# Ordering of the differential-attention query buffer and swapped keys on the Vector and Tensor engines

A Trainium2 kernel in raw Bass, reviewed for correctness before it was run.

## The reference

~~~python
import jax, jax.numpy as jnp
from jax import lax
import numpy as np
D_MODEL = 1024
BATCH = 1
SEQ = 256
DEPTH = 2
N_A_LAYERS = DEPTH // 2
N_B_LAYERS = DEPTH - N_A_LAYERS
NSA_HEADS = 16
NSA_HEAD_DIM = D_MODEL // NSA_HEADS
NSA_KV_GROUPS = 2
NSA_HEADS_PER_GROUP = NSA_HEADS // NSA_KV_GROUPS
NSA_KV_WIDTH = NSA_KV_GROUPS * NSA_HEAD_DIM
NSA_GATE_WIDTH = 3 * NSA_HEADS
NSA_IN_WIDTH = D_MODEL + 6 * NSA_KV_WIDTH + NSA_GATE_WIDTH
CMP_BLOCK = 32
CMP_STRIDE = 16
CMP_MLP_HIDDEN = 128
SLC_BLOCK = 64
SLC_TOPK = 16
WINDOW = 512
NSA_Q_BLOCK = 64
FORCE_BONUS = 1000.0
DIFF_HEADS = 8
DIFF_HEAD_DIM = D_MODEL // (2 * DIFF_HEADS)
DIFF_V_DIM = 2 * DIFF_HEAD_DIM
DIFF_Q_BLOCK = 128
ROPE_THETA = 500000.0
ROPE_FRACTION = 4
D_FF = 2816
DEEPNORM_ALPHA = (2 * DEPTH) ** 0.25
DEEPNORM_BETA = (8 * DEPTH) ** -0.25
NORM_EPS = 1e-5
NEG = -1e30
kernel_name = 'yoco_nsa_diffattn_macaron_deepnorm'
def partial_rope(x, positions):
    d = x.shape[-1]
    r = d // ROPE_FRACTION
    half = r // 2
    inv = ROPE_THETA ** (-jnp.arange(half, dtype=jnp.float32) * 2.0 / r)
    ang = positions.astype(jnp.float32)[:, None] * inv[None, :]
    cos = jnp.cos(ang)[:, None, :].astype(x.dtype)
    sin = jnp.sin(ang)[:, None, :].astype(x.dtype)
    x1 = x[..., :half]
    x2 = x[..., half:r]
    return jnp.concatenate([x1 * cos - x2 * sin, x1 * sin + x2 * cos, x[..., r:]], axis=-1)
def layer_norm(x, g, b):
    xf = x.astype(jnp.float32)
    mu = jnp.mean(xf, axis=-1, keepdims=True)
    var = jnp.mean(jnp.square(xf - mu), axis=-1, keepdims=True)
    return ((xf - mu) * lax.rsqrt(var + NORM_EPS) * g + b).astype(x.dtype)
def rms_norm(x, g):
    xf = x.astype(jnp.float32)
    return (xf * lax.rsqrt(jnp.mean(jnp.square(xf), axis=-1, keepdims=True) + NORM_EPS) * g).astype(x.dtype)
def post_norm(x, f, g, b):
    return layer_norm(DEEPNORM_ALPHA * x + f, g, b)
def swiglu(x, w_gate, w_up, w_down):
    return (jax.nn.silu(x @ w_gate) * (x @ w_up)) @ w_down
def compress(k, pos_emb, w1, b1, w2):
    B, S, G, Dh = k.shape
    n_c = (S - CMP_BLOCK) // CMP_STRIDE + 1
    idx = np.arange(n_c)[:, None] * CMP_STRIDE + np.arange(CMP_BLOCK)[None, :]
    blocks = k[:, idx] + pos_emb[:, None, :]
    blocks = jnp.swapaxes(blocks, 2, 3).reshape(B, n_c, G, CMP_BLOCK * Dh)
    return jax.nn.gelu(blocks @ w1 + b1) @ w2
def cmp_to_slc_matrix(n_c, n_sel):
    c0 = np.arange(n_c)[:, None] * CMP_STRIDE
    s0 = np.arange(n_sel)[None, :] * SLC_BLOCK
    ov = np.minimum(c0 + CMP_BLOCK, s0 + SLC_BLOCK) - np.maximum(c0, s0)
    return (np.clip(ov, 0, None) / CMP_BLOCK).astype(np.float32)
def nsa_mixer(x, w_in, pos_k, w1_k, b1_k, w2_k, pos_v, w1_v, b1_v, w2_v, w_out, positions):
    B, S, _ = x.shape
    H, G, Hg, Dh = NSA_HEADS, NSA_KV_GROUPS, NSA_HEADS_PER_GROUP, NSA_HEAD_DIM
    QB = NSA_Q_BLOCK
    proj = x @ w_in
    cuts = [int(c) for c in np.cumsum([D_MODEL] + [NSA_KV_WIDTH] * 6)]
    q, kc, vc, ks, vs, kw, vw, gates = jnp.split(proj, cuts, axis=-1)
    q = q.reshape(B, S, H, Dh) * (Dh ** -0.5)
    q_rot = partial_rope(q, positions)
    kv = lambda t: t.reshape(B, S, G, Dh)
    k_cmp = compress(kv(kc), pos_k, w1_k, b1_k, w2_k)
    v_cmp = compress(kv(vc), pos_v, w1_v, b1_v, w2_v)
    n_c = k_cmp.shape[1]
    n_sel = S // SLC_BLOCK
    k_blocks = partial_rope(kv(ks), positions).reshape(B, n_sel, SLC_BLOCK, G, Dh).transpose(0, 3, 1, 2, 4)
    v_blocks = kv(vs).reshape(B, n_sel, SLC_BLOCK, G, Dh).transpose(0, 3, 1, 2, 4)
    pad = ((0, 0), (WINDOW, 0), (0, 0), (0, 0))
    kw_pad = jnp.pad(partial_rope(kv(kw), positions), pad)
    vw_pad = jnp.pad(kv(vw), pad)
    cmp_end = jnp.asarray(np.arange(n_c) * CMP_STRIDE + CMP_BLOCK - 1)
    overlap = jnp.asarray(cmp_to_slc_matrix(n_c, n_sel))
    k_top = min(SLC_TOPK, n_sel)
    nqb = S // QB
    bi = jnp.arange(B)[:, None, None, None]
    gi = jnp.arange(G)[None, None, :, None]
    blk = jnp.arange(n_sel)
    def to_blocks(t):
        return jnp.moveaxis(t.reshape(B, nqb, QB, G, Hg, Dh), 1, 0)
    def step(args):
        qc, qr, i = args
        t = i * QB + jnp.arange(QB)
        vis = cmp_end[None, :] <= t[:, None]
        s = jnp.einsum('bqghd,bcgd->bqghc', qc, k_cmp).astype(jnp.float32)
        s = jnp.where(vis[None, :, None, None, :], s, NEG)
        p_cmp = jax.nn.softmax(s, axis=-1) * jnp.any(vis, axis=-1)[None, :, None, None, None]
        o_cmp = jnp.einsum('bqghc,bcgd->bqghd', p_cmp.astype(v_cmp.dtype), v_cmp)
        cur = t // SLC_BLOCK
        imp = jnp.einsum('bqghc,cn->bqgn', p_cmp, overlap)
        forced = (blk[None] == 0) | (blk[None] == cur[:, None]) | (blk[None] == cur[:, None] - 1)
        valid = blk[None] <= cur[:, None]
        imp = jnp.where(valid[None, :, None, :], imp + jnp.where(forced, FORCE_BONUS, 0.0)[None, :, None, :], NEG)
        _, sel = lax.top_k(imp, k_top)
        k_sel = k_blocks[bi, gi, sel]
        v_sel = v_blocks[bi, gi, sel]
        key_pos = sel[..., None] * SLC_BLOCK + jnp.arange(SLC_BLOCK)
        ok = key_pos <= t[None, :, None, None, None]
        s = jnp.einsum('bqghd,bqgnkd->bqghnk', qr, k_sel).astype(jnp.float32)
        s = jnp.where(ok[:, :, :, None], s, NEG)
        p = jax.nn.softmax(s.reshape(s.shape[:4] + (-1,)), axis=-1).reshape(s.shape)
        o_slc = jnp.einsum('bqghnk,bqgnkd->bqghd', p.astype(v_sel.dtype), v_sel)
        start = i * QB
        k_win = lax.dynamic_slice_in_dim(kw_pad, start, QB + WINDOW, axis=1)
        v_win = lax.dynamic_slice_in_dim(vw_pad, start, QB + WINDOW, axis=1)
        kpos = start - WINDOW + jnp.arange(QB + WINDOW)
        okw = (kpos[None] <= t[:, None]) & (kpos[None] > t[:, None] - WINDOW) & (kpos[None] >= 0)
        s = jnp.einsum('bqghd,bkgd->bqghk', qr, k_win).astype(jnp.float32)
        s = jnp.where(okw[None, :, None, None, :], s, NEG)
        p = jax.nn.softmax(s, axis=-1)
        o_win = jnp.einsum('bqghk,bkgd->bqghd', p.astype(v_win.dtype), v_win)
        return o_cmp, o_slc, o_win
    outs = lax.map(step, (to_blocks(q), to_blocks(q_rot), jnp.arange(nqb)))
    o_cmp, o_slc, o_win = [jnp.moveaxis(o, 0, 1).reshape(B, S, H, Dh) for o in outs]
    g = jax.nn.sigmoid(gates.reshape(B, S, 3, H))[..., None]
    o = g[:, :, 0] * o_cmp + g[:, :, 1] * o_slc + g[:, :, 2] * o_win
    return o.reshape(B, S, D_MODEL) @ w_out
def shared_kv(x, w_kv, positions):
    B, S, _ = x.shape
    k, v = jnp.split(x @ w_kv, [D_MODEL], axis=-1)
    k = k.reshape(B, S, 2, DIFF_HEADS, DIFF_HEAD_DIM)
    k1 = partial_rope(k[:, :, 0], positions)
    k2 = partial_rope(k[:, :, 1], positions)
    return k1, k2, v.reshape(B, S, DIFF_HEADS, DIFF_V_DIM)
def diff_mixer(x, k1, k2, v, w_q, lq1, lk1, lq2, lk2, subln_g, w_out, positions, lambda_init):
    B, S, _ = x.shape
    H, Dh, QB = DIFF_HEADS, DIFF_HEAD_DIM, DIFF_Q_BLOCK
    q = (x @ w_q).reshape(B, S, 2, H, Dh) * (Dh ** -0.5)
    q1 = partial_rope(q[:, :, 0], positions)
    q2 = partial_rope(q[:, :, 1], positions)
    lam = (jnp.exp(jnp.sum(lq1.astype(jnp.float32) * lk1.astype(jnp.float32)))
           - jnp.exp(jnp.sum(lq2.astype(jnp.float32) * lk2.astype(jnp.float32))) + lambda_init)
    nqb = S // QB
    to_blocks = lambda t: jnp.moveaxis(t.reshape(B, nqb, QB, H, Dh), 1, 0)
    kpos = jnp.arange(S)
    def step(args):
        q1b, q2b, i = args
        t = i * QB + jnp.arange(QB)
        mask = (kpos[None, :] <= t[:, None])[None, None]
        def attn_map(qb, k):
            s = jnp.einsum('bqhd,bkhd->bhqk', qb, k).astype(jnp.float32)
            return jax.nn.softmax(jnp.where(mask, s, NEG), axis=-1)
        a = attn_map(q1b, k1) - lam * attn_map(q2b, k2)
        return jnp.einsum('bhqk,bkhe->bqhe', a.astype(v.dtype), v)
    o = lax.map(step, (to_blocks(q1), to_blocks(q2), jnp.arange(nqb)))
    o = jnp.moveaxis(o, 0, 1).reshape(B, S, H, DIFF_V_DIM)
    o = rms_norm(o, subln_g) * (1.0 - lambda_init)
    return o.reshape(B, S, D_MODEL) @ w_out
def setup_inputs(seed: int = 0) -> dict:
    key = jax.random.key(seed)
    ks = jax.random.split(key, 32)
    f32 = jnp.float32
    nrm = lambda k, shape, scale: jax.random.normal(k, shape, f32) * scale
    D, F, Dh = D_MODEL, D_FF, NSA_HEAD_DIM
    L_flat = CMP_BLOCK * Dh
    return {
        'x': nrm(ks[0], (BATCH, SEQ, D), 1.0),
        'ffn1_w_gate': nrm(ks[1], (DEPTH, D, F), D ** -0.5),
        'ffn1_w_up': nrm(ks[2], (DEPTH, D, F), D ** -0.5),
        'ffn1_w_down': nrm(ks[3], (DEPTH, F, D), F ** -0.5 * DEEPNORM_BETA),
        'ffn2_w_gate': nrm(ks[4], (DEPTH, D, F), D ** -0.5),
        'ffn2_w_up': nrm(ks[5], (DEPTH, D, F), D ** -0.5),
        'ffn2_w_down': nrm(ks[6], (DEPTH, F, D), F ** -0.5 * DEEPNORM_BETA),
        'ln_g': 1.0 + nrm(ks[7], (DEPTH, 3, D), 0.02),
        'ln_b': nrm(ks[8], (DEPTH, 3, D), 0.02),
        'a_w_in': nrm(ks[9], (N_A_LAYERS, D, NSA_IN_WIDTH), D ** -0.5),
        'a_cmp_pos_k': nrm(ks[10], (N_A_LAYERS, CMP_BLOCK, Dh), 0.02),
        'a_cmp_w1_k': nrm(ks[11], (N_A_LAYERS, L_flat, CMP_MLP_HIDDEN), L_flat ** -0.5),
        'a_cmp_b1_k': nrm(ks[12], (N_A_LAYERS, CMP_MLP_HIDDEN), 0.02),
        'a_cmp_w2_k': nrm(ks[13], (N_A_LAYERS, CMP_MLP_HIDDEN, Dh), CMP_MLP_HIDDEN ** -0.5),
        'a_cmp_pos_v': nrm(ks[14], (N_A_LAYERS, CMP_BLOCK, Dh), 0.02),
        'a_cmp_w1_v': nrm(ks[15], (N_A_LAYERS, L_flat, CMP_MLP_HIDDEN), L_flat ** -0.5),
        'a_cmp_b1_v': nrm(ks[16], (N_A_LAYERS, CMP_MLP_HIDDEN), 0.02),
        'a_cmp_w2_v': nrm(ks[17], (N_A_LAYERS, CMP_MLP_HIDDEN, Dh), CMP_MLP_HIDDEN ** -0.5),
        'a_w_out': nrm(ks[18], (N_A_LAYERS, D, D), D ** -0.5 * DEEPNORM_BETA),
        'b_w_kv_shared': nrm(ks[19], (D, 2 * D), D ** -0.5),
        'b_w_q': nrm(ks[20], (N_B_LAYERS, D, D), D ** -0.5),
        'b_lambda_q1': nrm(ks[21], (N_B_LAYERS, DIFF_HEAD_DIM), 0.1),
        'b_lambda_k1': nrm(ks[22], (N_B_LAYERS, DIFF_HEAD_DIM), 0.1),
        'b_lambda_q2': nrm(ks[23], (N_B_LAYERS, DIFF_HEAD_DIM), 0.1),
        'b_lambda_k2': nrm(ks[24], (N_B_LAYERS, DIFF_HEAD_DIM), 0.1),
        'b_subln_g': 1.0 + nrm(ks[25], (N_B_LAYERS, DIFF_V_DIM), 0.02),
        'b_w_out': nrm(ks[26], (N_B_LAYERS, D, D), D ** -0.5 * DEEPNORM_BETA),
    }
def reference(x, ffn1_w_gate, ffn1_w_up, ffn1_w_down, ffn2_w_gate, ffn2_w_up, ffn2_w_down,
              ln_g, ln_b, a_w_in, a_cmp_pos_k, a_cmp_w1_k, a_cmp_b1_k, a_cmp_w2_k,
              a_cmp_pos_v, a_cmp_w1_v, a_cmp_b1_v, a_cmp_w2_v, a_w_out,
              b_w_kv_shared, b_w_q, b_lambda_q1, b_lambda_k1, b_lambda_q2, b_lambda_k2,
              b_subln_g, b_w_out):
    S = x.shape[1]
    positions = jnp.arange(S)
    k1 = k2 = v = None
    for layer in range(DEPTH):
        x = post_norm(x, 0.5 * swiglu(x, ffn1_w_gate[layer], ffn1_w_up[layer], ffn1_w_down[layer]),
                      ln_g[layer, 0], ln_b[layer, 0])
        if layer < N_A_LAYERS:
            mix = nsa_mixer(x, a_w_in[layer], a_cmp_pos_k[layer], a_cmp_w1_k[layer], a_cmp_b1_k[layer],
                            a_cmp_w2_k[layer], a_cmp_pos_v[layer], a_cmp_w1_v[layer], a_cmp_b1_v[layer],
                            a_cmp_w2_v[layer], a_w_out[layer], positions)
        else:
            j = layer - N_A_LAYERS
            lambda_init = 0.8 - 0.6 * float(np.exp(-0.3 * layer))
            mix = diff_mixer(x, k1, k2, v, b_w_q[j], b_lambda_q1[j], b_lambda_k1[j], b_lambda_q2[j],
                             b_lambda_k2[j], b_subln_g[j], b_w_out[j], positions, lambda_init)
        x = post_norm(x, mix, ln_g[layer, 1], ln_b[layer, 1])
        x = post_norm(x, 0.5 * swiglu(x, ffn2_w_gate[layer], ffn2_w_up[layer], ffn2_w_down[layer]),
                      ln_g[layer, 2], ln_b[layer, 2])
        if layer == N_A_LAYERS - 1:
            k1, k2, v = shared_kv(x, b_w_kv_shared, positions)
    return x
_drawn_inputs = setup_inputs
def setup_inputs(seed=0):
    import zlib
    import numpy as np
    out = dict(_drawn_inputs(seed))
    spreads = {}
    factors = {'a_cmp_pos_k': 23.298,
     'a_cmp_w1_k': 2.775,
     'a_cmp_b1_k': 64.0,
     'a_cmp_w2_k': 2.895,
     'a_cmp_pos_v': 8.0,
     'a_cmp_b1_v': 8.0,
     'b_lambda_q1': 8.0,
     'b_lambda_k1': 8.0,
     'b_subln_g': 27.523}
    for name, (base, spread) in spreads.items():
        noise = np.random.default_rng([zlib.crc32(name.encode()), seed]).standard_normal(out[name].shape)
        drawn = base * np.exp(spread * noise) if base else spread * noise
        out[name] = __import__('jax').numpy.asarray(drawn.astype(out[name].dtype))
    for name, factor in factors.items():
        out[name] = (out[name] * factor).astype(out[name].dtype)
    return out
~~~

## The kernel before

This version failed with a data race:

~~~text
RaceCondition: Single-core race (core 0)
WRITE(k_nat) without proper synchronization with prior op READ(k_nat) which is DVE instruction #384, but this WRITE is only synchronized with DVE instructions through #382.
Prior Instruction I-2285 : DVE TensorTensor wait:S[beside_hi]>=5 out=[dt.float32r@dqs_set+64:[[4096, 128], [128, 16], [1, 64]]] in=[dt.float32@k_nat_set:[[2048, 128], [1, 1024]], dt.float32@dqs_set:[[4096, 128], [128, 16], [1, 64]]] op=AluOpType.subtract  update:S[beside_ready]++1
Current Instruction I-2289 : DVE TensorScalarPtr wait:S[tile0_full]>=27 out=[dt.float32@k_nat_set:[[2048, 128], [1, 1024]]] in=[dt.float32@acc_set:[[2048, 128], [1, 1024]], 0.125] op0=AluOpType.mult reverse0=False op1=AluOpType.bypass reverse1=False apply_transpose=False is_tensor_scalar_addr=False is_scalar_tensor_tensor=False is_tensor_tensor_scan=False negate_second_output=False  update:S[acc_free]++1
~~~

Parts that the change does not touch are left out, as marked.

~~~python
from contextlib import ExitStack
import concourse.bass as bass
from concourse import mybir
F32 = mybir.dt.float32
F32R = mybir.dt.float32r
BF16 = mybir.dt.bfloat16
ALU = mybir.AluOpType
ACT = mybir.ActivationFunctionType
AX = mybir.AxisListType
P = 128
SEQ, D, FF, DEPTH = 256, 1024, 2816, 2
TOKS = SEQ // P
KT = D // P
FT = FF // P
NSA_HEADS, NSA_GROUPS, DH = 16, 2, 64
CMP_BLOCK, CMP_STRIDE, HID = 32, 16, 128
N_CMP = (SEQ - CMP_BLOCK) // CMP_STRIDE + 1
SLC_BLOCK, SLC_TOPK, WINDOW = 64, 16, 512
DIFF_HEADS, DIFF_V = 8, 128
ROT = DH // 4
KV_COLS = 6 * NSA_GROUPS * DH + 3 * NSA_HEADS
ALPHA = (2 * DEPTH) ** 0.25
EPS = 1e-5
NEG = -1e30
LAMBDA_INIT = 0.8 - 0.6 * 0.7408182206817179
assert SEQ // SLC_BLOCK <= SLC_TOPK and SEQ <= WINDOW
assert TOKS == 2 and KT == 8
C_COS, C_SIN, C_CMP, C_ANY, C_HEAD, C_COLS = 0, 32, 64, 96, 98, 106
KC, VC, KS, VS, KW, VW, GT = 0, 128, 256, 384, 512, 640, 768
SLOTS = 4
UNIT = 2048
G_FULL = FF // 512
HALF = FF - 512 * G_FULL
UNITS_GU = 4 * G_FULL + 2
UNITS_DOWN = FT // 2
UNITS_FFN = UNITS_GU + UNITS_DOWN
DOWN_GROUPS = [[0, 1, 2], [3, 4, 5, 6], [7, 8, 9, 10]]
assert HALF == 256 and DOWN_GROUPS[-1][-1] == UNITS_DOWN - 1
STAGES = ["ffn0", "nsa_in", "nsa_out", "ffn1", "kv", "ffn2", "diff_q", "diff_out", "ffn3"]
STAGE_UNITS = {"nsa_in": 8, "nsa_out": 4, "kv": 8, "diff_q": 4, "diff_out": 4}
STAGE_UNITS.update({f"ffn{i}": UNITS_FFN for i in range(4)})
NORM_OF = {"ffn0": 0, "nsa_out": 1, "ffn1": 2, "ffn2": 3, "diff_out": 4, "ffn3": 5}
# ... lines 43 to 52 left out
NSA_JOBS, NSA_TURNS = attention_jobs(NSA_HEADS // 2)
DIFF_JOBS, DIFF_TURNS = attention_jobs(DIFF_HEADS // 2)
NSA_UNIT_STEPS, DIFF_UNIT_STEPS = (10, 13, 16, 19), (4, 6, 8, 10)
LATE_PARTS = {1: (0, 1), 2: (2,), 3: (3,)}
# ... lines 57 to 63 left out
def count_events():
# ... lines 65 to 82 left out
    for stage in STAGES:
# ... lines 84 to 86 left out
        if stage == "nsa_in":
            turn.extend([("kc", 0), ("kc", 1)])
            pair("q", 0)
            turn.extend([("kr", 0), ("kr", 1), ("ks", 0), ("ks", 1)])
            four("qr", "nsa", 0)
            for i, _, tr, pv in job_steps(NSA_JOBS):
# ... lines 93 to 103 left out
        if stage == "diff_q":
            for name in ("kr", "ks"):
                for tok in range(TOKS):
                    four(name, "diff", tok)
            four("qr", "diff", 0)
            for i, _, tr, pv in job_steps(DIFF_JOBS):
                if tr:
                    turn.append(("p", "diff", i - 2))
                for part in LATE_PARTS.get(i, ()):
                    turn.append(("qr", "diff", 1, part))
                if ends_turn(DIFF_JOBS, pv, 2):
                    pair("x", "diff_o", 0)
# ... lines 116 to 121 left out
UNIT_OF, FILL_OF, TURN_OF, SPLIT_OF = count_events()
# ... lines 123 to 129 left out
N_UNITS = UNIT_OF["ffn3"] + UNITS_FFN
# ... lines 131 to 140 left out
def build_program(nc, x_in, const, squares_in, w_gates, w_ups, w_downs, ln_g, ln_b, w_in, w_out_a, cmp_pos, cmp_w1, cmp_b1,
                  cmp_w2, w_kv, w_q, lambdas, subln_g, w_out_b, out):
    with ExitStack() as ctx:
        def sb(name, shape, dt=F32, scope=ctx):
            return scope.enter_context(nc.sbuf_tensor(name, shape, dt))
        def sem(name):
            return ctx.enter_context(nc.semaphore(name))
# ... lines 148 to 223 left out
        acc = ctx.enter_context(nc.psum_tensor("acc", [P, 4, 512], F32))
        trb = ctx.enter_context(nc.psum_tensor("trb", [P, 2, 512], F32))
        aux = ctx.enter_context(nc.psum_tensor("aux", [P, 2, 512], F32))
# ... lines 227 to 242 left out
        beside_hi = sem("beside_hi")
        beside_ready = sem("beside_ready")
        k_dup = sem("k_dup")
        x_ready = sem("x_ready")
# ... lines 247 to 341 left out
        def _(pool):
# ... lines 343 to 352 left out
            def load_norm(k):
                if k:
                    pool.wait_ge(x_ready, 2 * k)
                if k in (1, 4):
                    kind, jobs = ("nsa", NSA_JOBS) if k == 1 else ("diff", DIFF_JOBS)
                    pool.wait_ge(tr_full, TURN_OF["p", kind, len(jobs) - 1] + 1)
                for j, w in enumerate((ln_g, ln_b)):
# ... lines 360 to 424 left out
        def _(act):
# ... lines 426 to 529 left out
            for j in range(2):
                copy_turned(("ks", j), nks[:, 1, j].rearrange("p g (t c) -> p (g t) c", c=P))
            act.wait_ge(acc_free, FILL_OF["nsa_in", 0, 1] + 1)
            for tok in range(TOKS):
# ... lines 534 to 574 left out
            for part in range(4):
                copy_heads(("kr", "diff"), 0, part, dks[:, 0])
            split_beside(6)
            for part in range(4):
                copy_heads(("kr", "diff"), 1, part, dks[:, 0])
            for part in range(4):
                copy_heads(("qr", "diff"), 0, part, dqs)
            for i, sc, tr, pv in job_steps(DIFF_JOBS):
                if tr:
                    copy_p("diff", i - 2, dpt)
                for part in LATE_PARTS.get(i, ()):
                    copy_heads(("qr", "diff"), 1, part, dqs)
                if sc:
                    exps("diff", DIFF_JOBS, i, len(NSA_JOBS))
                if i == 0:
                    split_beside(7)
# ... lines 591 to 602 left out
        def _(dve):
# ... lines 604 to 625 left out
            def split_beside(k):
# ... lines 627 to 632 left out
                else:
                    ins = dve.tensor_tensor(lo, src, hi.bitcast(F32), ALU.subtract)
                ins.then_inc(beside_ready, 1)
            def copy_turned(name, dst, k=4):
                t = TURN_OF[name]
# ... lines 638 to 747 left out
                        for a in range(2):
                            ins = dve.tensor_tensor(
                                blk[rr, b, 8 * a:8 * a + 8, g * N_CMP:(g + 1) * N_CMP],
                                lanes[:, a:a + N_CMP, :, r].rearrange("p c l -> p l c"),
                                bc(pos_sb[rr, b, 8 * a:8 * a + 8].unsqueeze(2), DH, 8, N_CMP), ALU.add)
                ins.then_inc(tr_free[t % 2], 1)
            def queries_out(tok):
                filled(dve, "nsa_in", 1, tok)
                dve.tensor_scalar(nq[:, tok, :], acc[:, 2 * tok:2 * tok + 2].rearrange("p a c -> p (a c)"),
                                  DH ** -0.5, None, ALU.mult).then_inc(acc_free, 1)
            def copy_queries(tok):
                for part in range(2):
                    copy_turned(("q", tok, part), nqt[:, 4 * part:4 * part + 4, tok * P:(tok + 1) * P])
            queries_out(0)
            copy_queries(0)
            dve.wait_ge(hid_ready, 2)
            for g in range(NSA_GROUPS):
                ins = dve.tensor_copy(hid_rep[:, g, :, 0:N_CMP],
                                      bc(hid[:, 1:2, g * N_CMP:(g + 1) * N_CMP], P, 8, N_CMP))
            ins.then_inc(cmp_ready, 1)
            dve.wait_ge(cmp_full, 1)
            for r in range(2):
                rr = slice(r * DH, (r + 1) * DH)
                ins = dve.tensor_copy(kcb[rr, :, r, 0:N_CMP],
                                      aux[rr, 0, 64:64 + 2 * N_CMP].rearrange("p (g c) -> p g c", g=2))
            ins.then_inc(cmp_ready, 1)
            dve.wait_ge(cmp_full, 2)
            heads8 = cst[:, C_HEAD:C_HEAD + 8].unsqueeze(2)
            for g in range(NSA_GROUPS):
                ins = dve.tensor_tensor(vcb[:, g], bc(aux[:, 1, 64 + g * DH:64 + (g + 1) * DH].unsqueeze(1), P, 8, DH),
                                        bc(heads8, P, 8, DH), ALU.mult)
            ins.then_inc(cmp_ready, 1)
            split_beside(2)
            dve.wait_ge(gate_exp, 1)
            gates = gate[:].rearrange("p t c -> p (t c)")
            link(dve.tensor_scalar(gates, gates, 1.0, None, ALU.add))
            dve.reciprocal(gates, gates)
            queries_out(1)
            def compressed_shift(tok):
                dve.wait_ge(cs_full, tok + 1)
                dve.tensor_tensor(cs[:, tok], aux[:, tok, 0:256].rearrange("p (h c) -> p h c", c=16),
                                  bc(cmp_mask[:, tok:tok + 1, :], P, NSA_HEADS, 16), ALU.add).then_inc(cs_copied, 1)
                dve.wait_ge(cs_copied, tok + 1)
                link(dve.tensor_reduce(cmax[:, tok, :], cs[:, tok], AX.X, ALU.max))
                dve.tensor_tensor(cs[:, tok], cs[:, tok], bc(cmax[:, tok, :].unsqueeze(2), P, NSA_HEADS, 16),
                                  ALU.subtract).then_inc(cs_shifted, 1)
            def compressed_share(tok):
                dve.wait_ge(cexp_done, tok + 1)
                link(dve.tensor_reduce(csum[:, tok, :], cs[:, tok], AX.X, ALU.add))
                link(dve.reciprocal(csum[:, tok, :], csum[:, tok, :]))
                link(dve.scalar_tensor_tensor(csum[:, tok, :], csum[:, tok, :], cst[:, C_ANY + tok:C_ANY + tok + 1],
                                              gate[:, tok, 0:NSA_HEADS], ALU.mult, ALU.mult))
            def nsa_mix(turn):
                tok, g = NSA_TURNS[turn]
                h0 = g * 8
                heads = slice(h0, h0 + 8)
                dve.wait_ge(exp_done, jobs_through(NSA_JOBS, turn))
                link(dve.reciprocal(share[:, :, 0:8], sums[:, tok, :, heads]))
                link(dve.tensor_tensor(share[:, :, 0:8], share[:, :, 0:8],
                                       gate[:, tok, NSA_HEADS:].rearrange("p (m h) -> p m h", m=2)[:, :, heads],
                                       ALU.mult))
                dve.wait_ge(turn_full, turn + 1)
                o = nq[:, tok, h0 * DH:(h0 + 8) * DH].rearrange("p (h d) -> p h d", d=DH)
                dst = [o] + [b.rearrange("p (h d) -> p h d", d=DH) for b in branch]
                parts = [(aux[:, 1], csum[:, tok, heads]), (acc[:, 2], share[:, 0, 0:8]), (acc[:, 3], share[:, 1, 0:8])]
                for to, (bank, f) in zip(dst, parts):
                    ins = dve.tensor_tensor(to, bank.rearrange("p (h d) -> p h d", d=DH),
                                            bc(f.unsqueeze(2), P, 8, DH), ALU.mult)
                ins.then_inc(turn_read, 1)
                dve.wait_ge(turn_read, turn + 1)
                link(dve.tensor_tensor(o, o, dst[1], ALU.add))
                dve.tensor_tensor(o, o, dst[2], ALU.add).then_inc(turn_mixed, 1)
            compressed_shift(0)
            for i, sc, tr, pv in job_steps(NSA_JOBS):
                if sc:
                    maxima(NSA_JOBS, i, 0)
                if i == 0:
                    copy_queries(1)
                if i == 1:
                    compressed_shift(1)
                if i == 2:
                    split_beside(3)
                    for tok in range(TOKS):
                        compressed_share(tok)
                if i in NSA_UNIT_STEPS:
                    k = NSA_UNIT_STEPS.index(i)
                    split_units(n0 + 8 + k, n0 + 9 + k)
                if pv >= 0 and NSA_JOBS[pv][3]:
                    nsa_mix(NSA_JOBS[pv][0])
                if ends_turn(NSA_JOBS, pv, 2):
                    x_low("nsa_o", 0)
            x_low("nsa_o", 1)
            out_stage("nsa_out")
            ffn_stage("ffn1", lambda: x_low("nsa_out", 1))
            n0 = UNIT_OF["kv"]
            x_low("ffn1", 1)
            for tok in range(TOKS):
                filled(dve, "kv", 0, tok)
                dve.tensor_copy(k_nat[:, tok, :], acc[:, 2 * tok:2 * tok + 2].rearrange("p a c -> p (a c)")).then_inc(
                    acc_free, 1)
                split_units(n0 + 4 + 2 * tok, n0 + 6 + 2 * tok)
            for tok in range(TOKS):
                filled(dve, "kv", 1, tok)
                dve.tensor_copy(v_b[:, tok, :], acc[:, 2 * tok:2 * tok + 2].rearrange("p a c -> p (a c)")).then_inc(
                    acc_free, 1)
                split_units(n0 + 8 + 2 * tok, n0 + 10 + 2 * tok)
            ffn_stage("ffn2", lambda: None)
            n0 = UNIT_OF["diff_q"]
            x_low("ffn2", 1)
            link(dve.tensor_tensor(lam_pr, lam_in[:, 0:4:2, :], lam_in[:, 1:4:2, :], ALU.mult))
            dve.tensor_reduce(lam[:, 0:2], lam_pr, AX.X, ALU.add).then_inc(lam_sum, 1)
            for k in range(4, 6):
                split_beside(k)
            def diff_queries_out(tok):
                filled(dve, "diff_q", 0, tok)
                dve.tensor_scalar(dq[:, tok, :], acc[:, 2 * tok:2 * tok + 2].rearrange("p a c -> p (a c)"),
                                  DH ** -0.5, None, ALU.mult).then_inc(acc_free, 1)
            diff_queries_out(0)
            dve.wait_ge(lam_exp, 1)
            link(dve.tensor_tensor(lam[:, 2:3], lam[:, 0:1], lam[:, 1:2], ALU.subtract))
            dve.tensor_scalar(lam[:, 3:4], lam[:, 2:3], LAMBDA_INIT, None, ALU.add)
            split_beside(6)
            for tok in range(TOKS):
                for part in range(4):
                    copy_turned(("ks", "diff", tok, part), dks[:, 1, 4 * part:4 * part + 4, tok * P:(tok + 1) * P])
                    if (tok, part) == (1, 1):
                        diff_queries_out(1)
            def diff_read(turn):
                tok, g = DIFF_TURNS[turn]
                heads = slice(4 * g, 4 * g + 4)
                dve.wait_ge(exp_done, len(NSA_JOBS) + jobs_through(DIFF_JOBS, turn))
                link(dve.reciprocal(share[:, :, 0:4], sums[:, tok, :, heads]))
                link(dve.tensor_scalar(share[:, 1, 0:4], share[:, 1, 0:4], lam[:, 3:4], None, ALU.mult))
                dve.wait_ge(turn_full, len(NSA_TURNS) + turn + 1)
                for m, dst in enumerate(diff_parts(turn)):
                    ins = dve.tensor_tensor(dst, acc[:, 2 + m].rearrange("p (h d) -> p h d", d=DIFF_V),
                                            bc(share[:, m, 0:4].unsqueeze(2), P, 4, DIFF_V), ALU.mult)
                ins.then_inc(turn_read, 1)
            def diff_parts(turn):
                tok, g = DIFF_TURNS[turn]
                return [v.rearrange("p (h d) -> p h d", d=DIFF_V)
                        for v in (dq[:, tok, g * 512:(g + 1) * 512], branch[0])]
            def diff_subtract(turn):
                o, t = diff_parts(turn)
                dve.wait_ge(turn_read, len(NSA_TURNS) + turn + 1)
                link(dve.tensor_tensor(o, o, t, ALU.subtract))
                link(dve.tensor_tensor(t, o, o, ALU.mult))
                link(dve.tensor_reduce(rms[:, 0, :], t, AX.X, ALU.add))
                dve.tensor_scalar(rms[:, 0, :], rms[:, 0, :], 1.0 / DIFF_V, EPS, ALU.mult, ALU.add).then_inc(
                    rms_ready, 1)
            def diff_norm(turn):
                o, _ = diff_parts(turn)
                dve.wait_ge(rms_pow, turn + 1)
                link(dve.tensor_tensor(o, o, bc(rms[:, 1, :].unsqueeze(2), P, 4, DIFF_V), ALU.mult))
                dve.scalar_tensor_tensor(o, o, 1.0 - LAMBDA_INIT, bc(sub_g[:].unsqueeze(1), P, 4, DIFF_V),
                                         ALU.mult, ALU.mult).then_inc(turn_mixed, 1)
            last = len(DIFF_TURNS) - 1
            for i, sc, tr, pv in job_steps(DIFF_JOBS):
                if sc:
                    maxima(DIFF_JOBS, i, len(NSA_JOBS))
                if i == 0:
                    split_beside(7)
                for turn in range(last):
                    if ends_turn(DIFF_JOBS, pv - 1, turn):
                        diff_subtract(turn)
                    if ends_turn(DIFF_JOBS, pv - 2, turn):
                        diff_norm(turn)
                if i in DIFF_UNIT_STEPS:
                    k = DIFF_UNIT_STEPS.index(i)
                    split_units(n0 + 4 + k, n0 + 5 + k)
                if pv >= 0 and DIFF_JOBS[pv][3]:
                    diff_read(DIFF_JOBS[pv][0])
                if ends_turn(DIFF_JOBS, pv, 2):
                    x_low("diff_o", 0)
            diff_subtract(last)
            diff_norm(last)
            x_low("diff_o", 1)
            out_stage("diff_out")
            ffn_stage("ffn3", lambda: x_low("diff_out", 1))
        @block.tensor
        def _(pe):
            def three(out_ap, s_hi, s_lo, hi, lo, first, last):
                pe.matmul(out_ap, s_hi, hi, start=first, stop=False)
                pe.matmul(out_ap, s_hi, lo, start=False, stop=False)
                return pe.matmul(out_ap, s_lo, hi, start=False, stop=last)
            def columns_unit(n, j, tok):
                hi, lo = weights(w_hi, n), weights(w_lo, n)
                cols = hi.shape[2]
                for k in range(4):
                    kt = 4 * (j % 2) + k
                    ins = three(acc[:, 2 * tok + j // 2, 0:cols], xt_hi[:, kt, tok * P:(tok + 1) * P],
                                xt_lo[:, kt, tok * P:(tok + 1) * P], hi[:, k, :], lo[:, k, :], kt == 0, kt == KT - 1)
                return ins
            def half_unit(n, j, tok):
                hi, lo = weights(w_hi, n), weights(w_lo, n)
                for kt in range(KT):
                    ins = three(acc[:, 2 * tok + j, 0:HALF], xt_hi[:, kt, tok * P:(tok + 1) * P],
                                xt_lo[:, kt, tok * P:(tok + 1) * P], hi[:, kt, :], lo[:, kt, :], kt == 0,
                                kt == KT - 1)
                return ins
            def rows_unit(s_hi, s_lo, tiles):
                def emit(n, j, tok):
                    hi, lo = weights(w_hi, n), weights(w_lo, n)
                    for k in range(2):
                        kt = 2 * j + k
                        sh, sl = (s[:, kt, tok * P:(tok + 1) * P] for s in (s_hi, s_lo))
                        for c in range(2):
                            cols = slice(c * 512, (c + 1) * 512)
                            ins = three(acc[:, 2 * tok + c], sh, sl, hi[:, k, cols], lo[:, k, cols], kt == 0,
                                        kt == tiles - 1)
                    return ins
                return emit
            def run_units(tok, n0, js, emit, ready=None, between=None):
                for pos, j in enumerate(js):
                    n = n0 + j
                    if between and pos in between:
                        between[pos]()
                    if tok == 0:
                        pe.wait_ge(lo_ready, n + 1 if ready is None else ready + pos)
                    ins = emit(n, j, tok)
                    if tok == 1:
                        ins.then_inc(unit_used, 1)
                return ins
            def turn_blocks(t, bank, blocks, wait):
                if wait is not None:
                    pe.wait_ge(tr_free[bank], wait)
                for j, b in enumerate(blocks):
                    ins = pe.transpose(trb[:, bank, j * P:(j + 1) * P], b, ident)
                ins.then_inc(tr_full, 1)
            def turn(name, blocks):
                t = TURN_OF[name]
# ... lines 979 to 982 left out
            def turn_x(stage, tok):
                pe.wait_ge(x_ready, 2 * NORM_OF[stage] + tok + 1)
                turn_wide(("x", stage, tok), x[:, tok, :])
            def copied(*name):
                t = TURN_OF[name]
                pe.wait_ge(tr_free[t % 2], t // 2 + 1)
# ... lines 989 to 994 left out
            def group(tok, e, n0, js, emit, between=None, operand=None):
                open_acc(e)
                if operand is not None:
                    for part in range(2):
                        copied(*operand, part)
                finish(tok, run_units(tok, n0, js, emit, between=between))
            def ffn_stage(stage, turn_rest, operand, next_x):
# ... lines 1002 to 1007 left out
                for part in range(2):
                    copied(*operand, 1, part)
                with pe.Fori(0, G_FULL - 1) as g:
                    pe.wait_ge(acc_free, 2 * g + e0)
# ... lines 1012 to 1029 left out
                for i, js in enumerate(DOWN_GROUPS):
                    if i == len(DOWN_GROUPS) - 1:
                        for tok in range(TOKS):
                            copied("h", stage, G_FULL, tok)
                    ins = run_units(0, n0 + UNITS_GU, js, emit, between={
                        len(js) - 1: lambda: turn_h(G_FULL, 1, 2)}
# ... lines 1036 to 1074 left out
            def values(kind, jobs, j, base, pt_sb, v_of, width, first, per_turn):
                turn_no, tok, heads, last = jobs[j]
                if j == 0 or jobs[j - 1][3]:
                    first(turn_no)
                copied("p", kind, j)
                k = 0
                for h in heads:
# ... lines 1082 to 1100 left out
            def turn_kr(m):
                pe.wait_ge(beside_ready, 2)
                turn(("kr", m), [beside[tok][:, 2 * m + g].rearrange("p s d -> p (s d)").bitcast(F32)
                                 for g in range(NSA_GROUPS) for tok in range(TOKS)])
            def swap_halves(name, of, src):
                t = TURN_OF[name]
                copied(*of)
                pe.wait_ge(tr_free[t % 2], t // 2)
                pe.matmul(trb[:, t % 2], swap, src, start=True, stop=True).then_inc(tr_full, 1)
            def hidden(b):
                copied("kc", b)
                pe.wait_ge(w1_in, 32)
                w = w1k if b == 0 else w1v[:]
                for pair in range(CMP_BLOCK // 2):
                    ins = pe.matmul(aux[:, b, 0:2 * N_CMP], w[:, pair, :], blk[:, b, pair, :], start=(pair == 0),
                                    stop=(pair == CMP_BLOCK // 2 - 1))
                ins.then_inc(hid_full, 1)
            def second_layer():
                pe.wait_ge(hid_ready, 1)
                pe.matmul(aux[:, 0, 64:64 + 2 * N_CMP], w2k2[:].rearrange("p r d -> p (r d)"), hid[:, 0, :],
                          start=True, stop=True).then_inc(cmp_full, 1)
                pe.wait_ge(cmp_ready, 1)
                for g in range(NSA_GROUPS):
                    ins = pe.matmul(aux[:, 1, 64 + g * DH:64 + (g + 1) * DH],
                                    hid_rep[:, g].rearrange("p h c -> p (h c)"), w2_sb[:, 1, :], start=True, stop=True)
                ins.then_inc(cmp_full, 1)
            def turn_q(tok):
                pe.wait_ge(acc_free, FILL_OF["nsa_in", 1, tok] + 1)
                turn_wide(("q", tok), nq[:, tok, :])
            def turn_heads(name, tok, part, k):
                pe.wait_ge(beside_ready, k + 1)
                turn((*name, tok, part), [beside[k][:, 4 * part + j].rearrange("p s d -> p (s d)").bitcast(F32)
                                          for j in range(4)])
            def compressed_scores(tok):
                for part in range(2):
                    copied("q", tok, part)
                if tok == 0:
                    pe.wait_ge(cmp_ready, 3)
                for pair in range(NSA_HEADS // 2):
                    ins = pe.matmul(aux[:, tok, pair * 32:(pair + 1) * 32], nqt[:, pair, tok * P:(tok + 1) * P],
                                    kcb[:, pair // 4].rearrange("p r c -> p (r c)"), start=True, stop=True)
                ins.then_inc(cs_full, 1)
            e = FILL_OF["nsa_in", 0, 0]
            group(0, e, n0, range(4), columns_unit, {3: lambda: turn_x("ffn0", 1)}, ("x", "ffn0", 0))
            group(1, e + 1, n0, range(4), columns_unit, None, ("x", "ffn0", 1))
            group(0, e + 2, n0 + 4, range(4), columns_unit, {2: lambda: turn_kc(0), 3: lambda: turn_kc(1)})
            group(1, e + 3, n0 + 4, range(4), columns_unit,
                  {0: lambda: hidden(0), 1: lambda: (hidden(1), turn_q(0)),
                   2: lambda: (turn_kr(0), turn_kr(1), second_layer()),
                   3: lambda: [swap_halves(("ks", m), ("kr", m), nks[:, 0, m].rearrange("p g t -> p (g t)"))
                               for m in range(2)]})
            compressed_scores(0)
            for part in range(4):
                turn_heads(("qr", "nsa"), 0, part, 2)
            def nsa_first(turn_no):
                tok, g = NSA_TURNS[turn_no]
                if turn_no:
                    pe.wait_ge(turn_read, turn_no)
                else:
                    pe.wait_ge(cs_copied, 2)
                    copied("pc")
                pe.matmul(aux[:, 1], pct[:, 2 * tok + g, :], vcb[:, g].rearrange("p h d -> p (h d)"), start=True,
                          stop=True)
            pe.wait_ge(masks_ready, 2)
            pe.wait_ge(acc_free, e + 3)
            for i, sc, tr, pv in job_steps(NSA_JOBS):
                if i in (0, 8):
                    for part in range(4):
                        copied("qr", "nsa", i // 8, part)
                if i == 0:
                    for m in range(2):
                        copied("ks", m)
                if i == 2:
                    pe.wait_ge(cs_copied, 1)
                if sc:
                    scores(NSA_JOBS, i, 0, lambda h, m: nqs[:, h], lambda h, m, part: nks[:, part, m, h // 8])
                if i == 0:
                    turn_q(1)
                if i == 1:
                    compressed_scores(1)
                if tr:
                    turn_p("nsa", i - 2, 0)
                if i == 3:
                    pe.wait_ge(cexp_done, 2)
                    turn(("pc",), [cs[:, tok, 8 * g:8 * g + 8].rearrange("p h c -> p (h c)")
                                   for tok in range(TOKS) for g in range(NSA_GROUPS)])
                if 3 <= i < 7:
                    turn_heads(("qr", "nsa"), 1, i - 3, 3)
                if pv >= 0:
                    values("nsa", NSA_JOBS, pv, 0, npt,
                           lambda h, m, kb: kv_a[:, kb, (VS, VW)[m] + (h // 8) * DH:(VS, VW)[m] + (h // 8 + 1) * DH],
                           DH, nsa_first, 8)
                if ends_turn(NSA_JOBS, pv, 2):
                    pe.wait_ge(turn_mixed, 2)
                    turn_wide(("x", "nsa_o", 0), nq[:, 0, :])
            out_stage("nsa_out", "nsa_o")
            ffn_stage("ffn1", lambda: turn_x("nsa_out", 1), ("x", "nsa_out"), True)
            n0, e = UNIT_OF["kv"], FILL_OF["kv", 0, 0]
            group(0, e, n0, range(4), columns_unit, {3: lambda: turn_x("ffn1", 1)}, ("x", "ffn1", 0))
            group(1, e + 1, n0, range(4), columns_unit, None, ("x", "ffn1", 1))
            group(0, e + 2, n0 + 4, range(4), columns_unit)
            group(1, e + 3, n0 + 4, range(4), columns_unit)
            ffn_stage("ffn2", lambda: None, ("x", "ffn1"), True)
            n0, e = UNIT_OF["diff_q"], FILL_OF["diff_q", 0, 0]
            def swap_keys(parts):
                for tok, part in parts:
                    swap_halves(("ks", "diff", tok, part), ("kr", "diff", tok, part),
                                dks[:, 0, 4 * part:4 * part + 4, tok * P:(tok + 1) * P])
            parts = [(tok, part) for tok in range(TOKS) for part in range(4)]
            group(0, e, n0, range(4), columns_unit,
                  {3: lambda: turn_x("ffn2", 1)}, ("x", "ffn2", 0))
            group(1, e + 1, n0, range(4), columns_unit,
                  {1: lambda: [turn_heads(("kr", "diff"), tok, part, 4 + tok) for tok, part in parts[:4]],
                   2: lambda: [turn_heads(("kr", "diff"), tok, part, 4 + tok) for tok, part in parts[4:]],
                   3: lambda: swap_keys(parts[:4])}, ("x", "ffn2", 1))
            swap_keys(parts[4:])
            for part in range(4):
                turn_heads(("qr", "diff"), 0, part, 6)
            pe.wait_ge(acc_free, e + 1)
            base = len(NSA_JOBS)
            def diff_first(turn_no):
                if turn_no:
                    pe.wait_ge(turn_read, len(NSA_TURNS) + turn_no)
            for i, sc, tr, pv in job_steps(DIFF_JOBS):
                if i in (0, 4):
                    for part in range(4):
                        copied("qr", "diff", i // 4, part)
                if sc:
                    scores(DIFF_JOBS, i, base, lambda h, m: dqs[:, 8 * m + h],
                           lambda h, m, part: dks[:, part, 8 * m + h])
                if tr:
                    turn_p("diff", i - 2, base)
                for part in LATE_PARTS.get(i, ()):
                    turn_heads(("qr", "diff"), 1, part, 7)
                if pv >= 0:
                    values("diff", DIFF_JOBS, pv, base, dpt,
                           lambda h, m, kb: v_b[:, kb, h * DIFF_V:(h + 1) * DIFF_V], DIFF_V, diff_first, 4)
                if ends_turn(DIFF_JOBS, pv, 2):
                    pe.wait_ge(turn_mixed, len(NSA_TURNS) + 2)
                    turn_wide(("x", "diff_o", 0), dq[:, 0, :])
            out_stage("diff_out", "diff_o")
            ffn_stage("ffn3", lambda: turn_x("diff_out", 1), ("x", "diff_out"), False)
def constants():
    import numpy as np
    c = np.zeros((P, C_COLS), np.float32)
    q = np.arange(P)
    squares = np.concatenate([np.eye(P), np.where(q[None, :] <= q[:, None], 0.0, NEG)], 1).astype(np.float32)
    half = ROT // 2
    inv = np.float32(500000.0) ** (-np.arange(half, dtype=np.float32) * np.float32(2.0) / np.float32(ROT))
    ang = np.arange(SEQ, dtype=np.float32)[:, None] * inv[None, :].astype(np.float32)
    for tok in range(TOKS):
        a = np.tile(ang[tok * P:(tok + 1) * P], (1, 2))
        c[:, C_COS + tok * ROT:C_COS + (tok + 1) * ROT] = np.cos(a)
        c[:, C_SIN + tok * ROT:C_SIN + (tok + 1) * ROT] = np.sin(a)
        end = np.arange(16) * CMP_STRIDE + CMP_BLOCK - 1
        sees = (end[None, :] <= (q + tok * P)[:, None]) & (np.arange(16) < N_CMP)[None, :]
        c[:, C_CMP + tok * 16:C_CMP + (tok + 1) * 16] = np.where(sees, 0.0, NEG)
        c[:, C_ANY + tok] = sees.any(1)
    c[:, C_HEAD:C_HEAD + 8] = (q[:, None] // 16) == np.arange(8)[None, :]
    return c, squares
def kernel(**inputs):
    import numpy as np
    import concourse.bacc as bacc
    from concourse.bass_utils import run_bass_kernel_spmd as run
    nc = bacc.Bacc("TRN2", target_bir_lowering=False, num_devices=1)
    arrays = {}
    def dram(name, a):
        a = np.ascontiguousarray(a)
        arrays[name] = a
        return nc.dram_tensor(name, a.shape, mybir.dt.from_np(a.dtype), kind="ExternalInput").ap()
    a = {k: np.asarray(v) for k, v in inputs.items()}
    def ffn(which):
        return [dram(f"ffn{b}_{which}_{layer}", a[f"ffn{b}_{which}"][layer]) for layer in range(DEPTH) for b in (1, 2)]
    def two(name):
        return [a[f"a_cmp_{name}_k"][0], a[f"a_cmp_{name}_v"][0]]
    args = [
        dram("x_in", a["x"][0]),
        dram("const", constants()[0]),
        dram("squares", constants()[1]),
        ffn("w_gate"), ffn("w_up"), ffn("w_down"),
        dram("norm_gain", a["ln_g"].reshape(3 * DEPTH, D)),
        dram("norm_bias", a["ln_b"].reshape(3 * DEPTH, D)),
        dram("w_in", a["a_w_in"][0]),
        dram("w_out_a", a["a_w_out"][0]),
        dram("cmp_pos", np.stack([p.reshape(CMP_BLOCK // 2, 2 * DH).T for p in two("pos")])),
        dram("cmp_w1", np.stack(two("w1"))),
        dram("cmp_b1", np.stack(two("b1"), axis=1)),
        dram("cmp_w2", np.stack(two("w2"))),
        dram("w_kv", a["b_w_kv_shared"]),
        dram("w_q", a["b_w_q"][0]),
        dram("lambdas", np.stack([a[f"b_lambda_{n}"][0] for n in ("q1", "k1", "q2", "k2")])),
        dram("subln_g", a["b_subln_g"][0]),
        dram("w_out_b", a["b_w_out"][0]),
        nc.dram_tensor("out", (SEQ, D), F32, kind="ExternalOutput").ap(),
    ]
    build_program(nc, *args)
    r = run(nc, [arrays], core_ids=[0])
    return r.results[0]["out"].reshape(1, SEQ, D)
~~~

## The change

The change closes a reported race on the storage that the natural-layout keys and the differential queries share. Before the Vector engine writes a token tile's queries over that tile's keys, it now waits until its own hi/lo split of those keys has completed. The Tensor engine also waits explicitly for every copied block of half-swapped keys before the first differential scores, as the NSA stage already does for its own swapped keys.

~~~diff
--- before.py
+++ after.py
@@ -859,8 +859,9 @@
             for k in range(4, 6):
                 split_beside(k)
             def diff_queries_out(tok):
                 filled(dve, "diff_q", 0, tok)
+                dve.wait_ge(beside_ready, 5 + tok)
                 dve.tensor_scalar(dq[:, tok, :], acc[:, 2 * tok:2 * tok + 2].rearrange("p a c -> p (a c)"),
                                   DH ** -0.5, None, ALU.mult).then_inc(acc_free, 1)
             diff_queries_out(0)
             dve.wait_ge(lam_exp, 1)
@@ -1224,8 +1225,11 @@
             for i, sc, tr, pv in job_steps(DIFF_JOBS):
                 if i in (0, 4):
                     for part in range(4):
                         copied("qr", "diff", i // 4, part)
+                if i == 0:
+                    for tok, part in parts:
+                        copied("ks", "diff", tok, part)
                 if sc:
                     scores(DIFF_JOBS, i, base, lambda h, m: dqs[:, 8 * m + h],
                            lambda h, m, part: dks[:, part, 8 * m + h])
                 if tr:
~~~

## The check

The check is the build for the chip, then a run in the instruction-level simulator with its race detector on. The run must end, and the outputs must be finite and agree with the reference within bounds. The ways it can end:

A. it passes
B. a data race: two accesses to the same memory (SBUF, PSUM or DRAM) that nothing orders, a PSUM bank conflict among them
C. a semaphore race: a wait that different increments can meet, or an increment or clear that is not ordered with a wait and can change what the wait sees
D. deadlock or hang: instructions wait on each other for ever, whether the build finds the cycle, the simulator stops, or the run times out
E. NaN or inf turns up in an output or on the way
F. wrong values: finite, but they differ from the reference by more than the check allows
G. a read of memory that was never written or still holds another tile's data, or an access out of bounds
H. the build refuses the kernel: no space, an operand or instruction that the hardware rules do not allow, or a check of the builder such as low-precision accumulation
I. the chip stops the program with an error

## The review, before the run

**Shared buffer `k_nat`/`dq`.** The report shows `split_beside(4)` reading all 1024 columns of tile 0 on the Vector engine, with `S[beside_hi]>=5`. The scaled copy out of `acc` then overwrites them. Program order on one engine did not count as ordering.

The new line is `dve.wait_ge(beside_ready, 5 + tok)`. The visible end of `split_beside` is `ins.then_inc(beside_ready, 1)`, once per call. On this engine the later calls come in the order 2, 3, 4, 5, 6, 7. The Tensor engine's `pe.wait_ge(beside_ready, k + 1)` uses the same count, and `turn_kr` waits for 2 after calls 0 and 1. So 5 means call 4 is complete and 6 means call 5 is complete. Calls 4 and 5 read tiles 0 and 1, which are the tiles that `dq[:, 0]` and `dq[:, 1]` replace.

**Other readers of the same bytes.** ScalarE makes the hi half. The Vector engine has waited for `beside_hi` at 5 and 6 before this write, so those reads are covered. If another engine rotates the keys, that must precede ScalarE's read; the code for it is not shown.

**Self-wait and deadlock.** Calls 4 and 5 are both issued before `diff_queries_out(0)`, and call 6 before `diff_queries_out(1)`. Neither wait depends on anything later in the queue. All visible increments of `beside_ready` come from one in-order engine, so no foreign increment can satisfy the wait. `turn_read` and `cs_copied` are already used this way.

**New waits on `tr_free`.** `copied("ks", "diff", tok, part)` asks for `tr_free[t % 2] >= t // 2 + 1`. The keys exist, since `swap_halves` uses the same names.
- Relative to the first `kr` turn T, the turns are `kr` T..T+7, `ks` T+8..T+15, `qr` T+16..T+19.
- If `turn` waits for the previous use of its bank, as `swap_halves` does with `t // 2`, turn T+16 has already waited for T+14, and T+17 for T+15.
- By i == 0 the larger `qr` counts have also been awaited, so the eight waits pass at once and cannot hang. They are redundant but harmless.
- The loop variables `tok` and `part` are rebound, but the nearby lambdas take their own parameters or use comprehension scopes.

**Progress around the second query copy.** `diff_queries_out(1)` sits after the `ks` copy (1, 1). Its accumulator group finishes before `swap_keys(parts[4:])`, so both `filled` and `beside_ready >= 6` can be met. The remaining swaps then drain.

**`acc` banks.** The Tensor engine waits only for `acc_free >= e + 1` before scores. Values go to banks 2 and 3, which by that count alone the second query group may still hold. The i == 1 `turn_heads(("qr", "diff"), 1, part, 7)` waits for `beside_ready >= 8`. Call 7 follows `diff_queries_out(1)`, so those banks are drained before values start. Score placement is in code not shown.

**`dqs` reuse.** Call 4's split lives inside `dqs`. ScalarE overwrites `dqs` with `qr` blocks only after copying both tiles' `kr` blocks, so the transposes that read the split have finished.

**Later writes to `dq`.** `diff_read` waits for `exp_done`. That follows the scores, the `qr` copies, the transposes and calls 6 or 7. The old query reads are therefore ordered.

**`share`, `rms`, `branch[0]`, `lam`.** Each reuse is separated by a wait, such as a `link`, `turn_read`, `rms_pow` or `lam_exp` wait. `lam[:, 3:4]` precedes call 6, so the same chain covers its read.

**Numerics, shapes and build.** No arithmetic, layout, dtype or allocation changes. The hi/lo scheme matches the NSA stage. Nothing after the old stop shows values, since that run ended before its outputs could be compared.

**Least trusted place.** The differential attention loop after the old stopping point deserves the least trust, particularly where splits 6 and 7 are stored and what `dpt` shares. A second race there would have been hidden by the first. The visible chains around it are closed.

Chances: A 0.64, B 0.18, C 0.02, D 0.04, E 0.01, F 0.07, G 0.02, H 0.01, I 0.01.

Forecast: A

## The result

The version passed the check.

## Why

The earlier failing run decides the main point. Its report names a read of tile 0 of `k_nat` by the Vector engine, at the `[[2048, 128], [1, 1024]]` pattern with no offset. It also names a write of the same bytes by the scale-by-0.125 instruction, and that write was synchronized with Vector instructions only "through #382", while the reader was #384. Both were in one in-order queue, and the detector did not take queue order as an ordering.

The reader carries `wait:S[beside_hi]>=5` and `update:S[beside_ready]++1`. Every visible `split_beside` call on this engine gives one such increment, and the Tensor engine counts call k as `pe.wait_ge(beside_ready, k + 1)`. Call 4 is therefore the fifth increment. `dve.wait_ge(beside_ready, 5 + tok)` asks for 5 before tile 0 is overwritten, which is that read's completion.

For tile 1 the wait is 6, the end of call 5. An older chain seems to give the same order:
- In the tile 1 group, `turn_heads(("kr", "diff"), tok, part, 4 + tok)` with tok = 1 makes the Tensor engine wait for `beside_ready` at 6.
- This stands before that group's last unit, and its matmuls precede what `filled(dve, "diff_q", 0, 1)` waits for.
- The tile 0 group shows no such wait on `beside_ready`, so tile 0 was exposed, as the report shows. The report stops there and says nothing of tile 1.

The new wait cannot hang by itself. In the Vector engine's queue, calls 4 and 5 stand first, then `diff_queries_out(0)`, then call 6, then the `ks` copies with `diff_queries_out(1)` among them. Both awaited calls are already issued.

Slips around this line (all not run):
- With `4 + tok`, tile 0 would wait only for call 3, and the reported race would remain.
- With `7 + tok`, tile 0 would wait for call 6, which stands later in the same queue, and the Vector engine would stop for ever.
- With the wait placed after the `tensor_scalar`, the write would be as unordered as before.

The second change waits for all eight `ks` copies before the first scores read `dks[:, part, 8 * m + h]`. With the first `kr` turn as T, the `ks` turns are T+8 to T+15 and the `qr` turns T+16 to T+19. `copied` asks for `t // 2 + 1` on the turn's bank. The `qr` turns have the same two parities and larger counts, and the loop has waited for them just before. The eight counts are thus reached already, and the waits cost no progress.

Whether these added waits were needed for the detector is not settled. The earlier run stopped at the first race, before any differential score, and no run with only one of the two changes is shown. The body of `turn`, which decides whether each transpose waits for the previous copy of its bank, is left out.

The arithmetic, layouts and allocations are unchanged. The pass shows that the outputs, which depend on code after the old stopping point that no earlier run shown had reached, agree with the reference within the check's bounds. It does not say which unseen lines order the remaining buffers, such as the storage behind splits 6 and 7.

## On a chip

No chip run is shown, so timing and the accuracy of the activation tables on silicon stay open. The Trainium skill, "VectorE: DVE Perf Modes", reports stale reads measured on trn2 for a same-engine read after write with no semaphore, but gives no measurement of one instruction's write after an earlier instruction's read, so whether the old order did harm on a chip is not known.

## The review in hindsight

The forecast was right. The deciding step was counting `beside_ready`: call 4 gives 5 and call 5 gives 6, the calls read the tiles that the queries replace, and both are issued before the waits. The check that the eight `ks` waits are met by the larger `qr` counts closed the risk of a hang at those waits.

One step needs to be told apart from the race: "Call 7 follows `diff_queries_out(1)`, so those banks are drained before values start." Here the Tensor engine waits for call 7's own increment, and the report's wording, "synchronized with DVE instructions through #382", suggests that a wait on one Vector instruction covers the earlier ones too. In the race there was no wait that reached the reader. A second ground is that call 7 splits data derived from the queries, so whoever prepared that data should have waited for the query copy; those lines are left out above.

The review also treated the two tile waits alike. The Tensor engine's wait on `beside_ready` inside the tile 1 group seems to give tile 1 an order of its own. The report cannot confirm this, since tile 0's write comes first in the queue and the report names one race.

## What to carry to other kernels

When two names share storage, check that the overwrite waits, directly or through a chain, on the completion of every earlier read, even when both instructions are on one engine: the race detector here did not accept queue order. Count the semaphore to the exact call, and where the awaited call is in the same queue, check that it stands before the wait. For each tile, look for an existing chain through another engine as well, since one tile may be covered where its neighbour is not.
